# A change to a kernel

A Trainium2 kernel in raw Bass. Each change is traced through the code before it is run; then its result is given, and at the end why.

## The inputs

From the reference program:

~~~python
D_MODEL = 1024
BATCH = 1
SEQ = 512
DEPTH = 1
D_MIX = D_MODEL
M_HEADS = 4
M_HEAD_DIM = 128
D_MLSTM = M_HEADS * M_HEAD_DIM
D_GMLP = D_MIX - D_MLSTM
G_GROUPS = 4
G_DIM = D_GMLP // G_GROUPS
CHUNK = 128
CONV_K = 4
N_EXPERTS = 32
TOP_K = 4
D_FF = D_MODEL
SWIGLU_LIMIT = 7.0
SWIGLU_ALPHA = 1.702
MOE_BLOCK = 128
EPS = 1e-6
PROJ_SIZES = (D_MLSTM, D_MLSTM, D_MLSTM, D_MLSTM, M_HEADS, M_HEADS, D_GMLP, D_GMLP)
D_PROJ = sum(PROJ_SIZES)
kernel_name = "hybrid_mlstm_gmlp_moe"
_drawn_inputs = setup_inputs
def setup_inputs(seed: int = 0) -> dict:
    key = jax.random.key(seed)
    ks = jax.random.split(key, 24)
    nrm = lambda k, shape, s: jax.random.normal(k, shape, jnp.float32) * s
    L = DEPTH
    return {
        "x": nrm(ks[0], (BATCH, SEQ, D_MODEL), 1.0),
        "norm1_gain": 1.0 + nrm(ks[1], (L, D_MODEL), 0.05),
        "w_in": nrm(ks[2], (L, D_MODEL, D_PROJ), D_MODEL ** -0.5),
        "conv_qk": nrm(ks[3], (L, CONV_K, 2 * D_MLSTM), CONV_K ** -0.5),
        "b_igate": nrm(ks[4], (L, M_HEADS), 0.1),
        "b_fgate": jnp.linspace(3.0, 6.0, M_HEADS, dtype=jnp.float32)[None] + nrm(ks[5], (L, M_HEADS), 0.1),
        "mlstm_norm_gain": 1.0 + nrm(ks[6], (L, M_HEADS, M_HEAD_DIM), 0.05),
        "gmlp_ln_gain": 1.0 + nrm(ks[7], (L, D_GMLP), 0.05),
        "w_spatial": nrm(ks[8], (L, G_GROUPS, CHUNK, CHUNK), CHUNK ** -0.5),
        "b_spatial": 1.0 + nrm(ks[9], (L, G_GROUPS, CHUNK), 0.1),
        "gmlp_out_gain": 1.0 + nrm(ks[10], (L, D_GMLP), 0.05),
        "w_out": nrm(ks[11], (L, D_MIX, D_MODEL), D_MIX ** -0.5),
        "norm2_gain": 1.0 + nrm(ks[12], (L, D_MODEL), 0.05),
        "w_router": nrm(ks[13], (L, D_MODEL, N_EXPERTS), D_MODEL ** -0.5),
        "b_router": nrm(ks[14], (L, N_EXPERTS), 0.01),
        "w_up": nrm(ks[15], (L, N_EXPERTS, D_MODEL, 2 * D_FF), D_MODEL ** -0.5),
        "b_up": nrm(ks[16], (L, N_EXPERTS, 2 * D_FF), 0.02),
        "w_down": nrm(ks[17], (L, N_EXPERTS, D_FF, D_MODEL), D_FF ** -0.5),
        "b_down": nrm(ks[18], (L, N_EXPERTS, D_MODEL), 0.02),
        "final_gain": 1.0 + nrm(ks[19], (D_MODEL,), 0.05),
    }
def setup_inputs(seed=0):
    import zlib
    import numpy as np
    out = dict(_drawn_inputs(seed))
    spreads = {}
    factors = {'b_igate': 64.0, 'b_up': 6.246, 'b_down': 7.218}
    for name, (base, spread) in spreads.items():
        noise = np.random.default_rng([zlib.crc32(name.encode()), seed]).standard_normal(out[name].shape)
        drawn = base * np.exp(spread * noise) if base else spread * noise
        out[name] = __import__('jax').numpy.asarray(drawn.astype(out[name].dtype))
    for name, factor in factors.items():
        out[name] = (out[name] * factor).astype(out[name].dtype)
    return out
~~~

## The kernel

This version passes the check below. Parts that the changes do not touch are left out, as marked.

~~~python
import concourse.bass as bass
from concourse import mybir
from contextlib import ExitStack
f32 = mybir.dt.float32
f16 = mybir.dt.float16
i32 = mybir.dt.int32
u32 = mybir.dt.uint32
ALU = mybir.AluOpType
ACT = mybir.ActivationFunctionType
AXX = mybir.AxisListType.X
P = 128
T = 512
D = 1024
NT = T // P
NK = D // P
H = 4
HD = 128
DH = H * HD
NE = 32
TOPK = 4
# ... lines 21 to 26 stand in the diff
EPS = 1e-6
BIG = 3.0e38
def hybrid_layer(nc, x, norm1_gain, w_in, conv_qk, b_igate, b_fgate, mlstm_norm_gain, gmlp_ln_gain,
                 w_spatial, b_spatial, gmlp_out_gain, w_out, norm2_gain, w_router, b_router,
                 w_up, b_up, w_down, b_down, final_gain, out):
    ctx = ExitStack()
    with ctx:
        def sb(name, shape, dt=f32):
            return ctx.enter_context(nc.sbuf_tensor(name, shape, dt))
        def sem(name):
            return ctx.enter_context(nc.semaphore(name))
        def sems(name, n):
# ... lines 39 to 44 stand in the diff
        PIECE = 4096
        def up(par):
            return W[par][:, 0:2 * UPH].rearrange("p (k g h c) -> p k g h c", k=NK, g=2, h=2)
        def down(par):
            return W[par][:, 2 * UPH:3 * UPH].rearrange("p (k n) -> p k n", k=NK)
        ident = sb("ident", [P, P])
        n2g = sb("n2g", [P, NK])
        idx_tab = sb("idx_tab", [P, NBMAX], u32)
        gate_tab = sb("gate_tab", [P, NBMAX + 1])
        order_tab = sb("order_tab", [P, NE], i32)
        base_tab = sb("base_tab", [P, NE + 3], i32)
        idx_g = sb("idx_g", [P, 1], u32)
        idx_s = sb("idx_s", [P, 1], u32)
        half = sb("half", [P, H])
        misc = sb("misc", [P, 3624])
        off = [0]
        def m(n):
            off[0] += n
            return misc[:, off[0] - n:off[0]]
        xg, xT, ysb = m(QC), m(QC), m(QC)
        z = m(512)
        sg, aT = m(256), m(256)
        BIAS0 = off[0]
# ... lines 68 to 73 stand in the diff
        lng = m(DH)
        tri, maskneg = m(P), m(P)
        rowsT = m(60)
        bg = m(8)
# ... lines 78 to 83 left out
        R = W[1]
        xnT = R[:, 0:4096].rearrange("p (k t) -> p k t", k=NK)
        HT = R[:, 0:2048].rearrange("p (b k t) -> p b k t", b=2, k=NK)
        HS = R[:, 2048:4096].rearrange("p (b n) -> p b n", b=2)
# ... lines 88 to 94 stand in the diff
        sigtmp = R[:, 12312:13336].rearrange("p (b n) -> p b n", b=2)
        ug = R[:, 14360:16408].rearrange("p (c n) -> p c n", c=NT)
        vg = R[:, 16408:18456].rearrange("p (c n) -> p c n", c=NT)
        G = R[:, 18456:24576]
        xin = G[:, 0:4096].rearrange("p (c n) -> p c n", c=NT)
        cm = [G[0:H, 768 * i:768 * (i + 1)].rearrange("p (c t) -> p c t", c=NT) for i in range(2)]
        Q = G[0:H, 1536:3584].rearrange("p (q c t) -> p q c t", q=4, c=NT)
        bT = G[0:H, 3584:4096].rearrange("p (c t) -> p c t", c=NT)
# ... lines 103 to 108 stand in the diff
        negM = G[0:H, 4620:5132].rearrange("p (c t) -> p c t", c=NT)
        wr = G[:, 5136:5392].rearrange("p (k n) -> p k n", k=NK)
        rb = G[:, 5392:5424]
        wg = G[:, 5424:5488].rearrange("p (k n) -> p k n", k=NK)
        sel = G[0:H, 5608:6120].rearrange("p (h t) -> p h t", h=H)
        grp = [W[0][:, 4096 * i:4096 * (i + 1)].rearrange("p (k n) -> p k n", k=NK) for i in range(6)]
        VG, VGG, QG, KG, UG, OG = range(6)
        wo = W[0][:, UPH:2 * UPH].rearrange("p (k n) -> p k n", k=NK)
        S = W[0][:, 2 * UPH:3 * UPH]
        xres = S[:, 0:4096].rearrange("p (c n) -> p c n", c=NT)
        hcat = S[:, 4096:8192].rearrange("p (c n) -> p c n", c=NT)
        vsqj = G[:, 2056:2568]
# ... lines 121 to 127 stand in the diff
            return R[:, off[0] - n:off[0]]
        v8 = r(32).rearrange("p (c n) -> p c n", c=NT)
        i8 = r(32).bitcast(u32).rearrange("p (c n) -> p c n", c=NT)
        idxf = r(16).rearrange("p (c k) -> p c k", c=NT)
        gate = r(16).rearrange("p (c k) -> p c k", c=NT)
        gsum = r(4)
        grec = r(4)
        OH = r(512).rearrange("p (c k e) -> p c k e", c=NT, k=TOPK)
        OHD = r(512).rearrange("p (c k e) -> p c k e", c=NT, k=TOPK)
        Mk = r(128).rearrange("p (c e) -> p c e", c=NT)
# ... lines 138 to 145 stand in the diff
        stri = r(128)
        tre = r(36)
        cnt = r(8)
        cnt_i = cnt.bitcast(i32)
# ... lines 150 to 153 left out
        before = r(36)
# ... lines 155 to 161 left out
        U16 = r(256).bitcast(f16).rearrange("p (a t) -> p a t", a=16)
        UT16 = r(256).bitcast(f16).rearrange("p (a t) -> p a t", a=16)
        G16 = r(768).bitcast(f16).rearrange("p (a g) -> p a g", a=16)
        Ug = r(512).rearrange("p (a t) -> p a t", a=16)
        tok_s, gate_s = r(48).bitcast(f16)[0:BT, :], r(96)[0:BT, :]
        spread16 = r(64).bitcast(f16)[0:BT, :].rearrange("p (j t) -> p j t", j=H)
# ... lines 168 to 173 stand in the diff
        s_tile = sems("s_tile", NT)
        s_late_e, s_before, s_place, s_atp, s_order = (sem("s_late_e"), sem("s_before"), sem("s_place"), sem("s_atp"),
                                                       sem("s_order"))
        s_gb, s_gtab, s_small_tab, s_spread, s_g32 = (sem("s_gb"), sem("s_gtab"), sem("s_small_tab"), sem("s_spread"),
                                                      sem("s_g32"))
        s_rows, s_wg, s_small, s_late = sem("s_rows"), sem("s_wg"), sem("s_small"), sem("s_late")
        s_grp = sems("s_grp", 6)
        s_wo, s_xres = sem("s_wo"), sem("s_xres")
        s_const = sem("s_const")
        s_xsq, s_xs, s_xT, s_xTe = sem("s_xsq"), sem("s_xs"), sem("s_xT"), sem("s_xTe")
        s_rT, s_rTe = sem("s_rT"), sem("s_rTe")
        s_gates, s_gneg, s_gln, s_lf = sem("s_gates"), sem("s_gneg"), sem("s_gln"), sem("s_lf")
        s_btok, s_rtok, s_rbT, s_q, s_tq, s_tqe = (sem("s_btok"), sem("s_rtok"), sem("s_rbT"), sem("s_q"),
                                                  sem("s_tq"), sem("s_tqe"))
        s_proj, s_pev = sem("s_proj"), sem("s_pev")
        s_conv, s_sig, s_qk = sem("s_conv"), sem("s_sig"), sem("s_qk")
        s_vnm, s_vsq, s_vh = sem("s_vnm"), sem("s_vsq"), sem("s_vh")
        s_wspT, s_wspe, s_wspm = sem("s_wspT"), sem("s_wspe"), sem("s_wspm")
        s_sp, s_hg, s_hsq, s_hgr = sem("s_sp"), sem("s_hg"), sem("s_hsq"), sem("s_hgr")
        s_nm, s_s, s_k = sem("s_nm"), sem("s_s"), sem("s_k")
        s_at, s_e, s_wt, s_kw = sem("s_at"), sem("s_e"), sem("s_wt"), sem("s_kw")
        s_p, s_nd = sem("s_p"), sem("s_nd")
        s_xc, s_lsq, s_hm = sem("s_xc"), sem("s_lsq"), sem("s_hm")
        s_hT, s_hTe, s_out, s_h, s_h2, s_hs = (sem("s_hT"), sem("s_hTe"), sem("s_out"), sem("s_h"), sem("s_h2"),
                                              sem("s_hs"))
        s_nT, s_nTe, s_lg, s_lge = sem("s_nT"), sem("s_nTe"), sem("s_lg"), sem("s_lge")
        s_rowst = sems("s_rowst", NT)
        s_trash = sem("s_trash")
        s_rc, s_v8, s_ex = sem("s_rc"), sem("s_v8"), sem("s_ex")
# ... lines 203 to 209 stand in the diff
        m_u = sems("m_u", 4)
        m_z, m_gl, m_sg, m_lc, m_t, m_act, m_aT = (sem(n) for n in ("m_z", "m_gl", "m_sg", "m_lc", "m_t", "m_act",
# ... lines 212 to 218 stand in the diff
        def chained(eng, name):
            n = [0]
            def link(ins):
                n[0] += 1
                ins.then_inc(ch[name], 1)
                eng.wait_ge(ch[name], n[0])
# ... lines 225 to 228 left out
        def load_piece(eng, par, n, e):
            to = W[par][:, PIECE * n:PIECE * (n + 1)]
# ... lines 231 to 235 left out
        def load_bias_up(eng, par, e):
            src = b_up[0, e].rearrange("e (a j c) -> (e j) a c", j=H, c=128)
            eng.dma_start(bias_up[par][0:P:BT, :].rearrange("p (a c) -> p a c", c=128), src).then_inc(s_bu[par], 16)
        def load_bias_dn(eng, par, e):
            src = b_down[0, e].rearrange("e (j c) -> (e j) c", j=H)
            eng.dma_start(bias_dn[par][0:P:BT, :], src).then_inc(s_bd[par], 16)
        block = ctx.enter_context(nc.Block())
        @block.sync
        def _(sp):
            for c in range(NT):
                sp.dma_start(xin[:, c, :], x[0, P * c:P * (c + 1), :]).then_inc(s_tile[c], 16)
            rows = rows_src
            for r0, n, src in ((0, 8, norm1_gain[0].rearrange("(k p) -> k p", p=P)), (8, 4, mlstm_norm_gain[0]),
                               (12, 4, gmlp_out_gain[0].rearrange("(k p) -> k p", p=P)),
                               (16, 8, norm2_gain[0].rearrange("(k p) -> k p", p=P)),
                               (24, 32, conv_qk[0].rearrange("j (f p) -> (j f) p", p=P)), (56, 4, b_spatial[0])):
                sp.dma_start(rows[r0:r0 + n, :], src).then_inc(s_rows, 16)
            for slot, c0 in ((QG, 0), (KG, 512), (VG, 1024), (OG, 1536), (VGG, 2568), (UG, 2056)):
# ... lines 254 to 259 stand in the diff
            def first(par, n):
                load_piece(sp, par, n, slice(par, par + 1))
            first(0, 0)
            first(0, 1)
# ... lines 264 to 271 stand in the diff
                    first(0, 5)
                if c == NT - 1:
                    sp.wait_ge(s_out, 2 * NT)
                    first(0, 2)
                    sp.wait_ge(s_bz, 1)
                    for par in range(2):
                        load_bias_up(sp, par, slice(par, par + 1))
                        load_bias_dn(sp, par, slice(par, par + 1))
                sp.wait_ge(s_hs, c + 1)
                rows = slice(P * H * c, P * H * (c + 1))
                sp.dma_start(hres[rows, :].rearrange("(p j) n -> p (j n)", j=H), xres[:, c, :]).then_inc(s_rowst[c], 16)
                sp.dma_start(hsrow[rows, :].rearrange("(p j) n -> p (j n)", j=H), HS[:, c % 2, :])\
                    .then_inc(s_rowst[c], 16)
            first(0, 3)
            sp.wait_ge(s_lge, NT)
            first(1, 5)
            for c in range(NT):
# ... lines 289 to 295 stand in the diff
            first(1, 3)
            with sp.Fori(1, NE // 2) as i:
                for par in range(2):
                    e = bass.ts(sp.value_load(order_tab[0:1, bass.ts(2 * i + par, 1)], min_val=0, max_val=NE - 1), 1)
                    done = sp.value_load(base_tab[0:1, bass.ts(2 * i + (par - 1), 1)], min_val=1, max_val=NBMAX - 1)
                    for n in range(6):
                        sp.wait_ge((*m_u, m_yh, m_y)[n], done)
                        sp.nop(nofuse=True)
                        if n == 1:
                            sp.wait_ge(m_z, done)
                            sp.nop(nofuse=True)
                            load_bias_up(sp, par, e)
                        if n == 4:
                            sp.wait_ge(m_yb, done)
                            sp.nop(nofuse=True)
                            load_bias_dn(sp, par, e)
                        if n >= AHEAD:
                            sp.wait_ge(s_w[par][n - AHEAD], 16 * i + 16)
                        load_piece(sp, par, n, e)
# ... lines 315 to 330 stand in the diff
            link = chained(pool, "pool")
            link(pool.memset(half[:], -0.5))
            link(pool.memset(ident[:], 0.0))
            pool.affine_select(out=ident[:], in_=ident[:], compare_op=ALU.not_equal, fill=1.0, base=0,
                               pattern=[[-1, P]], channel_multiplier=1).then_inc(s_const, 1)
            link(pool.memset(tri, 1.0))
            pool.affine_select(out=tri, in_=tri, compare_op=ALU.is_ge, fill=0.0, base=0,
                               pattern=[[1, P]], channel_multiplier=-1).then_inc(s_const, 1)
            link(pool.memset(maskneg, 0.0))
            pool.affine_select(out=maskneg, in_=maskneg, compare_op=ALU.is_ge, fill=-BIG, base=0,
                               pattern=[[1, P]], channel_multiplier=-1).then_inc(s_const, 1)
            link(pool.memset(sel, 0.0))
            pool.affine_select(out=sel, in_=sel, compare_op=ALU.not_equal, fill=1.0, base=0,
                               pattern=[[-1, H], [0, P]], channel_multiplier=1).then_inc(s_const, 1)
            def rstd(col, n, done):
                link(pool.tensor_scalar(col, col, 1.0 / n, EPS, ALU.mult, ALU.add))
                pool.tensor_tensor(col, col, half[:, 0:col.shape[1]], ALU.pow).then_inc(done, 1)
            for c in range(NT):
                pool.wait_ge(s_xsq, c + 1)
                rstd(st[:, c:c + 1], D, s_xr)
            pool.wait_ge(s_wspe, 1)
            pool.affine_select(out=wspT.rearrange("p (g t) -> p g t", g=H), in_=wspT.rearrange("p (g t) -> p g t", g=H),
                               compare_op=ALU.is_ge, fill=0.0, base=0,
                               pattern=[[0, H], [1, P]], channel_multiplier=-1).then_inc(s_wspm, 1)
# ... lines 355 to 365 left out
                step(c)
            pool.wait_ge(s_p, NT * H)
            pool.wait_ge(s_hm, NT)
# ... lines 369 to 375 stand in the diff
            pool.memset(zrow, 0.0).then_inc(s_rc, 1)
            link(pool.memset(stri, 1.0))
            link(pool.affine_select(out=stri, in_=stri, compare_op=ALU.is_gt, fill=0.0, base=0,
                                    pattern=[[1, P]], channel_multiplier=-1))
            pool.tensor_copy(stri16, stri).then_inc(s_rc, 1)
            link(pool.memset(tre, 1.0))
            pool.affine_select(out=tre, in_=tre, compare_op=ALU.is_gt, fill=0.0, base=0,
                               pattern=[[1, 36]], channel_multiplier=-1).then_inc(s_rc, 1)
            for c in range(NT):
                pool.wait_ge(s_h2, c + 1)
                rstd(st[:, 40 + c:41 + c], D, s_hr)
            pool.wait_ge(s_rc, 8)
            for buf in (hres, hsrow):
                pool.dma_start(buf[T * H:NROW, :], zrow).then_inc(s_trash, 16)
# ... lines 390 to 392 left out
            pool.wait_ge(s_tab, 1)
            total = pool.value_load(base_tab[0:1, NE:NE + 1], min_val=NE, max_val=NBMAX - 1)
            def gather(g):
                pool.tensor_copy(idx_g[:], idx_tab[:, bass.ts(g, 1)]).then_inc(m_ig, 1)
                pool.wait_ge(m_ig, g + 1)
                pool.nop(nofuse=True)
                pool.indirect_dma_start(out=xg, out_offset=None, in_=hsrow,
# ... lines 400 to 429 stand in the diff
            pool.nop(nofuse=True)
            pool.memset(idx_s[:], 0).then_inc(f_ready, 1)
            for c in range(NT):
                pool.wait_ge(f_sq, c + 1)
                rstd(st_f[:, c:c + 1], D, f_r)
        @block.scalar
        def _(act):
            link = chained(act, "act")
            act.dma_start(wg, w_in[0, :, 2048:2056].rearrange("(k p) n -> p k n", p=P)).then_inc(s_wg, 16)
            act.dma_start(bg[:, 0:4], b_igate.broadcast_to([P, H])).then_inc(s_gb, 16)
            act.dma_start(bg[:, 4:8], b_fgate.broadcast_to([P, H])).then_inc(s_gb, 16)
            for c in range(NT):
                act.wait_ge(s_tile[c], 16)
                act.activation(qkT[:, 2 * c:2 * c + 2, :], xin[:, c, :].rearrange("p (a n) -> p a n", a=2), ACT.Square,
                               accum_out=st[:, c:c + 1]).then_inc(s_xsq, 1)
            act.dma_start(lng, gmlp_ln_gain.broadcast_to([P, DH])).then_inc(s_small, 16)
            act.dma_start(rb, b_router.broadcast_to([P, NE])).then_inc(s_small, 16)
# ... lines 447 to 485 left out
            def squares_vg(c):
                act.wait_ge(s_vnm, c + 1)
                after_squares()
                act.activation(vsqj, vg[:, c, :], ACT.Square, bias=st[:, 12 + c:13 + c],
                               accum_out=st[:, 16 + c:17 + c]).then_inc(s_vsq, 1)
                squares[0] = (s_vsq, c + 1)
            def squares_gating(c):
                act.wait_ge(s_hg, c + 1)
                after_squares()
                act.activation(vsqj, hcat[:, c, DH:D], ACT.Square, accum_out=st[:, 20 + c:21 + c]).then_inc(s_hsq, 1)
# ... lines 496 to 504 left out
            def squares_heads(c):
                act.wait_ge(s_xc, c + 1)
                after_squares()
                for h in range(H):
                    act.activation(vsqj[:, HD * h:HD * (h + 1)], hcat[:, c, HD * h:HD * (h + 1)], ACT.Square,
                                   accum_out=st[:, 24 + h:25 + h]).then_inc(s_lsq, 1)
                squares[0] = (s_lsq, H * (c + 1))
            def squares_h(c):
# ... lines 513 to 515 left out
                act.activation(sq1k, xres[:, c, :], ACT.Square, accum_out=st[:, 40 + c:41 + c]).then_inc(s_h2, 1)
# ... lines 517 to 528 left out
            act.activation(G32, G16, ACT.Copy).then_inc(s_g32, 1)
            act.wait_ge(s_tab, 1)
            total = act.value_load(base_tab[0:1, NE:NE + 1], min_val=NE, max_val=NBMAX - 1)
            with act.Fori(0, total) as g:
# ... lines 533 to 541 stand in the diff
            V = nc.vector
            V.memset(qkpre[:, :, 0:3], 0.0)
            link(V.memset(vaug[:, :, :, HD:HD + 1], 1.0))
            def x_norm(c):
                dve.wait_ge(s_xr, c + 1)
                V.tensor_scalar(xin[:, c, :], xin[:, c, :], st[:, c:c + 1], None, ALU.mult).then_inc(s_xs, 1)
            x_norm(0)
            for c in range(NT):
# ... lines 550 to 556 left out
                for hf in range(2):
                    i = 2 * c + hf
                    dve.wait_ge(s_xT, i + 1)
                    V.tensor_tensor(xnT[:, 4 * hf:4 * hf + 4, P * c:P * (c + 1)],
                                    B[6 + hf][:].rearrange("p (k t) -> p k t", k=4),
                                    rowsT[:, 4 * hf:4 * hf + 4].unsqueeze(2).broadcast_to([P, 4, P]), ALU.mult)\
# ... lines 563 to 565 left out
            link(V.tensor_tensor(gf, B[4][:, 0:32].rearrange("p (c n) -> p c n", c=NT),
                                 bg.unsqueeze(1).broadcast_to([P, NT, 8]), ALU.add))
            link(V.tensor_scalar(gtmp, gf[:, :, 4:8], -1.0, None, ALU.mult))
# ... lines 569 to 584 left out
            def silu(f):
                dve.wait_ge(s_sig, f + 1)
                V.scalar_tensor_tensor(qkT[:, f, :], qkT[:, f, :], 1.0 if f < 4 else HD ** -0.5,
                                       sigtmp[:, f % 2, :], ALU.mult, ALU.mult).then_inc(s_qk, 1)
# ... lines 589 to 627 left out
            def vg_mean(c):
                dve.wait_ge(s_pev, 17 + 2 * c)
                V.tensor_scalar(st[:, 12 + c:13 + c], st[:, 8 + c:9 + c], -1.0 / DH, None, ALU.mult).then_inc(s_vnm, 1)
            def vg_norm(c):
# ... lines 632 to 634 left out
                V.tensor_tensor(vg[:, c, :], vg[:, c, :], lng, ALU.mult).then_inc(s_vh, 1)
# ... lines 636 to 646 left out
            def exponents(c):
                dve.wait_ge(s_nm, c + 1)
                if c >= 2:
                    dve.wait_ge(s_wt, c - 1)
# ... lines 651 to 654 left out
            def weights(c):
                dve.wait_ge(s_e, c + 1)
                dve.wait_ge(s_s, c + 1)
                V.tensor_tensor(WT[:, c, :], AT[:, c % 2, :], B[3][:], ALU.mult).then_inc(s_wt, 1)
            def numerators(c):
                if c >= 1:
                    dve.wait_ge(s_hm, c)
                for h in range(H):
# ... lines 663 to 667 left out
                    else:
# ... lines 669 to 672 left out
                        V.tensor_tensor(ND[:, h, :], ND[:, h, :], b[:, 0:129], ALU.add).then_inc(s_nd, 1)
                dve.wait_ge(s_nd, H * (c + 1))
            def heads_norm(c):
# ... lines 676 to 683 left out
                V.tensor_tensor(hc, hc, neg.unsqueeze(2).broadcast_to([P, H, HD]), ALU.add).then_inc(s_xc, 1)
# ... lines 685 to 698 left out
            def residual(c, n):
# ... lines 700 to 703 left out
                V.tensor_tensor(xres[:, c, s], B[n][:], xres[:, c, s], ALU.add).then_inc(s_h, 1)
# ... lines 705 to 708 left out
            def second_norm(c):
# ... lines 710 to 712 left out
                if c == 0:
                    dve.wait_ge(s_n2row, 16)
# ... lines 715 to 725 left out
            def top_experts(c):
# ... lines 727 to 736 left out
                link(V.tensor_reduce(Mk[:, c, :], OH[:, c].rearrange("p k e -> p e k"), AXX, ALU.add))
# ... lines 738 to 751 left out
            for c in range(NT):
# ... lines 753 to 762 left out
                if c == 0:
                    dve.wait_ge(s_rc, 8)
                    V.tensor_copy(iota_f, iota_i)
                    V.tensor_copy(iota16, iota_i)
                    V.tensor_copy(tokm, tokm_i)
                    V.tensor_copy(spread16, ident[0:BT, 0:BT].unsqueeze(1).broadcast_to([BT, H, BT]))
                    V.tensor_copy(spread, ident[0:BT, 0:BT].unsqueeze(1).broadcast_to([BT, H, BT]))
# ... lines 770 to 776 stand in the diff
                    link(V.tensor_scalar(expb, ones, partf[:, 0:1], None, ALU.mult))
            top_experts(NT - 1)
            V.tensor_tensor(gate, v8[:, :, 0:TOPK], v8[:, :, 0:1].broadcast_to([P, NT, TOPK]), ALU.subtract)\
                .then_inc(s_v8, 1)
            dve.wait_ge(s_cnt, 1)
            link(V.tensor_scalar(cnt_i[0:NE, 1:2], B[0][0:NE, 0:1], float(BT - 1), None, ALU.add))
            link(V.tensor_scalar(cnt_i[0:NE, 2:3], cnt_i[0:NE, 1:2], 5, None, ALU.logical_shift_right))
            link(V.tensor_scalar(cnt[0:NE, 4:5], cnt_i[0:NE, 2:3], 1.0, None, ALU.max))
            link(V.tensor_scalar(late[0:NE, 0:1], cnt[0:NE, 4:5], 1.0, late[0:NE, 1:2], ALU.is_equal, ALU.mult))
            V.tensor_scalar(nbb[0:NE, P:P + NE], ones[0:NE, 0:NE], late[0:NE, 0:1], None, ALU.mult).then_inc(s_nbb, 1)
            link(V.tensor_scalar(nbb[0:NE, 0:P], ones[0:NE, :], cnt[0:NE, 4:5], None, ALU.mult))
            dve.wait_ge(s_late_e, 1)
            link(V.scalar_tensor_tensor(before[0:NE, 0:NE], B[5][0:NE, 0:NE], late[0:NE, 0:1], tre[0:NE, 0:NE],
                                        ALU.subtract, ALU.add))
# ... lines 791 to 793 left out
            link(V.scalar_tensor_tensor(pos, bbs[:, 0:NE].unsqueeze(1).broadcast_to([P, NT, NE]), float(BT),
                                        B[2][:, 0:128].rearrange("p (c e) -> p c e", c=NT), ALU.mult, ALU.add))
            link(V.tensor_tensor(OHD, OH, pos.unsqueeze(2).broadcast_to([P, NT, TOPK, NE]), ALU.mult))
            link(V.tensor_reduce(dest, OHD, AXX, ALU.add))
            desti = lo.bitcast(i32)
            link(V.tensor_copy(desti, dest))
            hii = hi.bitcast(i32)
            link(V.tensor_scalar(hii, desti, 5, None, ALU.logical_shift_right))
            link(V.tensor_scalar(desti, desti, 31, None, ALU.bitwise_and))
            V.tensor_copy(hi16, hii)
            link(V.tensor_copy(lo16, desti))
            slots = iota16[:, 0:BT].unsqueeze(1).broadcast_to([P, 16, BT])
# ... lines 806 to 813 stand in the diff
            V.tensor_scalar(behind[0:NE, 0:NE + 1], iota_f[0:NE, 0:NE + 1], late[0:NE, 2:3], None, ALU.is_gt)
            V.tensor_scalar(atp[0:NE, 0:NE], iota_f[0:NE, 0:NE], late[0:NE, 2:3], None, ALU.is_equal).then_inc(s_atp, 1)
            dve.wait_ge(s_tabs, 1)
            V.tensor_copy(tok_s, B[3][0:BT, 0:NBMAX]).then_inc(s_small_tab, 1)
            dve.wait_ge(s_order, 1)
            V.tensor_copy(base_tab[:, 0:NE + 1], B[7][:, 0:NE + 1])
            V.tensor_scalar(base_tab[:, NE + 1:NE + 2], B[7][:, NE:NE + 1], -1.0, None, ALU.add)
# ... lines 821 to 828 stand in the diff
            link(V.tensor_tensor(gate, gate, grec.unsqueeze(2).broadcast_to([P, NT, TOPK]), ALU.mult))
            V.tensor_tensor(Ug.rearrange("p (c k) t -> p c k t", c=NT), U16.rearrange("p (c k) t -> p c k t", c=NT),
                            gate.unsqueeze(3).broadcast_to([P, NT, TOPK, BT]), ALU.mult).then_inc(s_ug, 1)
            dve.wait_ge(s_tabs, 2)
            V.tensor_copy(gate_s, B[7][0:BT, 0:NBMAX]).then_inc(s_small_tab, 1)
            dve.wait_ge(s_spread, 2)
            V.tensor_copy(gate_tab[:, 1:NBMAX + 1], B[6][:, 0:NBMAX]).then_inc(s_gtab, 1)
            dve.wait_ge(s_gtab, 1)
            def block_front(g, par, lead):
                glu, lin = z[:, 0:256], z[:, 256:512]
                if lead:
                    dve.wait_ge(m_aT, g)
                dve.wait_ge(m_u[3], g + 1)
                V.tensor_tensor(z, B[0][:], bias_up[par], ALU.add).then_inc(m_z, 1)
# ... lines 843 to 846 left out
                V.scalar_tensor_tensor(lin, lin, 1.0, glu, ALU.add, ALU.mult).then_inc(m_t, 1)
                dve.wait_ge(m_t, g + 1)
                dve.wait_ge(m_sg, g + 1)
                V.tensor_tensor(glu.rearrange("p (m r i) -> p m i r", m=2, r=4),
                                lin.rearrange("p (m i r) -> p m i r", m=2, r=4),
                                sg.rearrange("p (m i r) -> p m i r", m=2, r=4), ALU.mult).then_inc(m_act, 1)
                x_turn(g + 1)
            def block_out(g, par):
                dve.wait_ge(m_y, g)
                dve.wait_ge(m_is, g)
# ... lines 857 to 863 stand in the diff
                dve.wait_ge(m_xg, 16 * g + 16)
                V.transpose(xT, xg).then_inc(m_xT, 1)
            dve.wait_ge(s_tab, 1)
            x_turn(0)
            def expert(par, i, first, last):
                dve.wait_ge(s_bu[par], 16 * i + 16)
                dve.nop(nofuse=True)
                V.stream_shuffle(bias_up[par], bias_up[par], [0] * BT).then_inc(s_buc, 1)
                dve.wait_ge(s_buc, 2 * i + (par + 1))
# ... lines 873 to 881 stand in the diff
                dve.wait_ge(s_bdc, 2 * i + (par + 1))
                dve.nop(nofuse=True)
# ... lines 884 to 891 stand in the diff
            expert(1, 0, base(1), base(2))
            with dve.Fori(1, NE // 2) as i:
# ... lines 894 to 905 stand in the diff
            def project(n, lhs, rhs, slot):
                pe.wait_ge(s_grp[slot], 16)
                if n >= 2:
# ... lines 909 to 965 left out
            def chunk_products(c):
# ... lines 967 to 972 left out
                if c >= 1:
                    pe.wait_ge(s_wt, c)
# ... lines 975 to 982 left out
            def chunk_heads(c):
                pe.wait_ge(s_wt, c + 1)
# ... lines 985 to 1058 left out
            pe.wait_ge(s_rc, 8)
# ... lines 1060 to 1072 left out
            def table(U, G, bank):
                for a in range(NT * TOPK):
                    ins = mm(B[bank][0:BT, 0:NBMAX], U[:, a, :], G[:, a, :], start=(a == 0), stop=(a == NT * TOPK - 1))
                ins.then_inc(s_tabs, 1)
            def spread_table(n, sp, small, bank):
                pe.wait_ge(s_small_tab, n)
                mm(B[bank][:, 0:NBMAX], sp.rearrange("p j t -> p (j t)"), small, start=True, stop=True)\
                    .then_inc(s_spread, 1)
            pe.wait_ge(s_ug, 1)
            table(UT16, G16, 3)
# ... lines 1083 to 1090 left out
            def block_up(g, par, before, loaded):
                pe.wait_ge(m_xT, g + 1)
                if before:
                    pe.wait_ge(m_z, g)
                for k in range(NK):
                    if loaded is not None and k % 2 == 0:
                        pe.wait_ge(s_w[par][k // 2], loaded)
                        pe.nop(nofuse=True)
                    for j in range(H):
                        ins = mm(B[0][BT * j:BT * (j + 1), :].rearrange("p (g h c) -> p g h c", g=2, h=2),
                                 xT[:, BT * k:BT * (k + 1)], up(par)[:, k, :, :, P * j:P * (j + 1)],
                                 start=(k == 0), stop=(k == NK - 1))
                    if k % 2 == 1:
                        ins.then_inc(m_u[k // 2], 1)
            def block_down(g, par, loaded):
                pe.wait_ge(m_aT, g)
                for q in range(NK):
                    if loaded is not None and q % 4 == 0:
                        pe.wait_ge(s_w[par][4 + q // 4], loaded)
                        pe.nop(nofuse=True)
                    for j in range(H):
                        ins = mm(B[5][BT * j:BT * (j + 1), 0:QC], aT[:, BT * q:BT * (q + 1)],
                                 down(par)[:, q, QC * j:QC * (j + 1)], start=(q == 0), stop=(q == NK - 1))
                    if q % 4 == 3:
                        ins.then_inc(m_yh if q == 3 else m_y, 1)
            def expert(par, i, first, last):
                lead = not isinstance(first, int)
                block_up(first, par, lead, 16 * i + 16)
                if lead:
                    block_down(first, 1 - par, 16 * i + 16 * par)
                with pe.If_lt(pe.to_reg(first + 1), pe.to_reg(last)):
                    with pe.Fori(first + 1, last) as g:
                        block_up(g, par, True, None)
                        block_down(g, par, 16 * i + 16)
            def base(e):
                return pe.value_load(base_tab[0:1, bass.ts(e, 1)], min_val=1, max_val=NBMAX - 1)
            pe.wait_ge(s_tab, 1)
            expert(0, 0, 0, base(1))
            expert(1, 0, base(1), base(2))
            with pe.Fori(1, NE // 2) as i:
                for par in range(2):
                    expert(par, i, base(2 * i + par), base(2 * i + par + 1))
            total = pe.value_load(base_tab[0:1, NE:NE + 1], min_val=NE, max_val=NBMAX - 1)
            block_down(total, 1, 16 * (NE // 2))
_INS = ["x", "norm1_gain", "w_in", "conv_qk", "b_igate", "b_fgate", "mlstm_norm_gain", "gmlp_ln_gain",
        "w_spatial", "b_spatial", "gmlp_out_gain", "w_out", "norm2_gain", "w_router", "b_router",
        "w_up", "b_up", "w_down", "b_down", "final_gain"]
_OUTS = [((1, T, D), "float32")]
# ... lines 1139 to 1155 left out
~~~

## The check

Each version is built for the chip and then run in the instruction-level simulator with its race detector on. The run must end, and the outputs must be finite and agree with the reference within bounds. A version can fail by a data race, a semaphore race, a deadlock, NaN or inf, wrong values, a read of memory that it has not written, or a refusal by the build. The simulator fills memory that was never written with NaN and refuses most reads of bytes that still belong to an earlier tile.

## Change 1, to the kernel above

~~~diff
--- before.py
+++ after.py
@@ -21,6 +21,7 @@
 BT = 32
 NBMAX = T * TOPK // BT + NE
 NROW = (T + BT) * H
+YROW = (T * TOPK + BT) * H
 QC = D // H
 LIMIT = 7.0
 ALPHA = 1.702
@@ -39,6 +40,7 @@
             return [sem(f"{name}{i}") for i in range(n)]
         hres = nc.dram_tensor("hres", (NROW, QC), f32, kind="Internal").ap()
         hsrow = nc.dram_tensor("hsrow", (NROW, QC), f32, kind="Internal").ap()
+        yrow = nc.dram_tensor("yrow", (YROW, QC), f32, kind="Internal").ap()
         WSZ = 24576
         W = [sb("W0", [P, WSZ]), sb("W1", [P, WSZ])]
         UPH = NK * 2 * 512
@@ -68,6 +70,8 @@
         bias_all = [m(512 + QC), m(512 + QC)]
         bias_up = [b[:, 0:512] for b in bias_all]
         bias_dn = [b[:, 512:512 + QC] for b in bias_all]
+        idx_y = m(NBMAX).bitcast(u32)
+        assert off[0] <= 3624
         off[0] = 0
         vaug = m(NT * H * 129).rearrange("p (c h d) -> p c h d", c=NT, h=H)
         wspT = m(DH)
@@ -88,7 +92,6 @@
         qkpre = R[:, 4096:8216].rearrange("p (f t) -> p f t", f=8)
         WT = R[:, 4096:6144].rearrange("p (c n) -> p c n", c=NT)
         kw = R[:, 6144:7680].rearrange("p (c n) -> p c n", c=3)
-        n2row = R[:, 4096:5120]
         logits = misc[:, 1024:1152].rearrange("p (c n) -> p c n", c=NT)
         qkT = R[:, 8216:12312].rearrange("p (f t) -> p f t", f=8)
         osig = R[:, 12312:14360].rearrange("p (c n) -> p c n", c=NT)
@@ -103,6 +106,7 @@
         mp = G[0:H, 4096:4101]
         Ml = G[0:H, 4104:4108]
         AT = G[:, 0:1024].rearrange("p (b n) -> p b n", b=2)
+        n2row = G[:, 0:1024]
         ND = G[:, 1024:1540].rearrange("p (h d) -> p h d", h=H)
         Cst = G[:, 1540:2056].rearrange("p (h d) -> p h d", h=H)
         hnT = G[:, 2572:4620].rearrange("p (b k t) -> p b k t", b=2, k=NK)
@@ -121,7 +125,9 @@
         sq1k = misc[:, 0:1024]
         wsp_src = ug[:, 0, :].rearrange("p (g s) -> p g s", g=H)
         rows_src = ug[0:60, 1, 0:P]
-        st_f = W[0][:, 9216:9220]
+        yfin = W[0][:, 0:16384].rearrange("p (c n) -> p c n", c=NT)
+        hfin = W[0][:, 16384:20480].rearrange("p (c n) -> p c n", c=NT)
+        grow, sqf, st_f = W[0][:, 20480:21504], W[0][:, 21504:22528], W[0][:, 22528:22532]
         off[0] = 8216
         def r(n):
             off[0] += n
@@ -138,8 +144,8 @@
         pos = r(128).rearrange("p (c e) -> p c e", c=NT)
         iota_i = r(96).bitcast(i32)
         iota_f = r(96)
-        tokm_i = r(4).bitcast(i32)
-        tokm = r(4)
+        tokm_i = r(16).bitcast(i32)
+        tokm = r(16)
         part_i = r(4).bitcast(i32)
         partf = r(4)
         ones = r(128)
@@ -168,6 +174,7 @@
         spread = r(128)[0:BT, :].rearrange("p (j t) -> p j t", j=H)
         G32 = misc[:, QC:QC + 1536].rearrange("p (a g) -> p a g", a=16)
         rowf = r(96)
+        tok_i = r(96).bitcast(i32)
         zrow = r(256)
         assert off[0] <= 14336
         B = [ctx.enter_context(nc.psum_tensor(f"B{i}", [P, 512], f32)) for i in range(8)]
@@ -203,7 +210,7 @@
         s_mk, s_cnt, s_nbb, s_bb, s_ug, s_tabs, s_tab = (sem("s_mk"), sem("s_cnt"), sem("s_nbb"), sem("s_bb"),
                                                                 sem("s_ug"), sem("s_tabs"), sem("s_tab"))
         s_w = [sems(f"s_w{par}_", 6) for par in range(2)]
-        s_n2row = sem("s_n2row")
+        s_n2row, s_ytab = sem("s_n2row"), sem("s_ytab")
         s_bu, s_bd = sems("s_bu", 2), sems("s_bd", 2)
         s_bz, s_buc, s_bdc = sem("s_bz"), sem("s_buc"), sem("s_bdc")
         m_xg, m_xT = sem("m_xg"), sem("m_xT")
@@ -212,7 +219,7 @@
                                                                    "m_aT"))
         m_yh = sem("m_yh")
         m_y, m_yb, m_ys, m_sc, m_is, m_ig = sem("m_y"), sem("m_yb"), sem("m_ys"), sem("m_sc"), sem("m_is"), sem("m_ig")
-        f_sq, f_out = sem("f_sq"), sem("f_out")
+        f_sq, f_out, f_pair, f_sum = sem("f_sq"), sem("f_out"), sem("f_pair"), sem("f_sum")
         f_ready, f_y, f_r = sem("f_ready"), sem("f_y"), sem("f_r")
         s_xr, s_vr, s_hsr, s_lr, s_hr = sem("s_xr"), sem("s_vr"), sem("s_hsr"), sem("s_lr"), sem("s_hr")
         ch = {n: sem(f"chain_{n}") for n in ("dve", "pool", "act")}
@@ -254,6 +261,8 @@
                 sp.dma_start(grp[slot], wcols(c0)).then_inc(s_grp[slot], 16)
             sp.wait_ge(s_proj, 8)
             sp.dma_start(wo, w_out[0].rearrange("(k p) n -> p k n", p=P)).then_inc(s_wo, 16)
+            sp.wait_ge(s_wt, NT)
+            sp.dma_start(n2row, norm2_gain.broadcast_to([P, D])).then_inc(s_n2row, 16)
             sp.wait_ge(s_proj, 24)
             for c in range(NT):
                 sp.dma_start(xres[:, c, :], x[0, P * c:P * (c + 1), :]).then_inc(s_xres, 16)
@@ -264,8 +273,7 @@
             sp.wait_ge(s_p, NT * H)
             sp.wait_ge(s_hm, NT)
             sp.wait_ge(s_hg, NT)
-            sp.dma_start(n2row, norm2_gain.broadcast_to([P, D])).then_inc(s_n2row, 16)
-            first(1, 4)
+            first(1, 1)
             for c in range(NT):
                 if c == NT - 2:
                     sp.wait_ge(s_hTe, 2 * NT)
@@ -289,7 +297,7 @@
                 sp.wait_ge(s_rowst[c], 32)
             first(0, 4)
             first(1, 0)
-            first(1, 1)
+            first(1, 4)
             sp.wait_ge(s_gtab, 1)
             sp.wait_ge(s_trash, 32)
             first(1, 2)
@@ -315,16 +323,19 @@
             done = sp.value_load(base_tab[0:1, NE - 1:NE], min_val=1, max_val=NBMAX - 1)
             sp.wait_ge(m_y, done)
             sp.nop(nofuse=True)
-            sp.dma_start(W[0][:, 4096:5120], final_gain.rearrange("(a n) -> a n", a=1).broadcast_to([P, D]))\
+            sp.dma_start(grow, final_gain.rearrange("(a n) -> a n", a=1).broadcast_to([P, D]))\
                 .then_inc(s_late, 16)
+            for c in range(NT):
+                rows = slice(P * H * c, P * H * (c + 1))
+                sp.dma_start(hfin[:, c, :], hres[rows, :].rearrange("(p j) n -> p (j n)", j=H)).then_inc(s_tile[c], 16)
             sp.wait_ge(f_ready, 1)
             for c in range(NT):
-                rows = slice(P * H * c, P * H * (c + 1))
-                sp.dma_start(W[0][:, D * c:D * (c + 1)], hres[rows, :].rearrange("(p j) n -> p (j n)", j=H))\
+                rows = slice(P * H * TOPK * c, P * H * TOPK * (c + 1))
+                sp.dma_start(yfin[:, c, :], yrow[rows, :].rearrange("(p r) n -> p (r n)", r=H * TOPK))\
                     .then_inc(s_tile[c], 16)
             for c in range(NT):
                 sp.wait_ge(f_y, c + 1)
-                sp.dma_start(out[0, P * c:P * (c + 1), :], W[0][:, D * c:D * (c + 1)]).then_inc(f_out, 16)
+                sp.dma_start(out[0, P * c:P * (c + 1), :], hfin[:, c, :]).then_inc(f_out, 16)
             sp.wait_ge(f_out, 16 * NT)
         @block.gpsimd
         def _(pool):
@@ -369,7 +380,8 @@
             pool.wait_ge(s_hgr, NT)
             pool.memset(misc[:, BIAS0:BIAS0 + 2 * (512 + QC)], 0.0).then_inc(s_bz, 1)
             pool.iota(iota_i, pattern=[[1, NBMAX]], base=0, channel_multiplier=0).then_inc(s_rc, 1)
-            pool.iota(tokm_i, pattern=[[H * P, NT]], base=-H * T, channel_multiplier=H).then_inc(s_rc, 1)
+            pool.iota(tokm_i, pattern=[[TOPK * P, NT], [1, TOPK]], base=-TOPK * T, channel_multiplier=TOPK)\
+                .then_inc(s_rc, 1)
             pool.iota(part_i[:, 0:1], pattern=[[0, 1]], base=0, channel_multiplier=1).then_inc(s_rc, 1)
             pool.memset(ones, 1.0).then_inc(s_rc, 1)
             pool.memset(ones16, 1.0).then_inc(s_rc, 1)
@@ -400,30 +412,33 @@
                                         in_offset=bass.IndirectOffsetOnAxis(ap=idx_g[:, 0:1], axis=0))\
                     .then_inc(m_xg, 16)
             def scatter(g):
-                pool.tensor_copy(idx_s[:], idx_tab[:, bass.ts(g, 1)]).then_inc(m_is, 1)
+                pool.tensor_copy(idx_s[:], idx_y[:, bass.ts(g, 1)]).then_inc(m_is, 1)
                 pool.wait_ge(m_is, g + 1)
                 pool.wait_ge(m_ys, g + 1)
                 pool.nop(nofuse=True)
-                pool.indirect_dma_start(out=hres, out_offset=bass.IndirectOffsetOnAxis(ap=idx_s[:, 0:1], axis=0),
-                                        in_=ysb, in_offset=None, compute_op=ALU.add).then_inc(m_sc, 16)
+                pool.indirect_dma_start(out=yrow, out_offset=bass.IndirectOffsetOnAxis(ap=idx_s[:, 0:1], axis=0),
+                                        in_=ysb, in_offset=None).then_inc(m_sc, 16)
             gather(0)
             pool.wait_ge(m_xT, 1)
             gather(1)
             pool.wait_ge(m_xT, 2)
             gather(2)
-            with pool.Fori(3, total + 1) as g:
+            pool.wait_ge(m_xT, 3)
+            gather(3)
+            pool.wait_ge(s_ytab, 1)
+            scatter(0)
+            with pool.Fori(4, total + 1) as g:
                 pool.wait_ge(m_xT, g)
                 pool.nop(nofuse=True)
                 gather(g)
+                pool.wait_ge(m_sc, 16 * (g - 3))
+                pool.nop(nofuse=True)
                 scatter(g - 3)
-                pool.wait_ge(m_sc, 16 * (g - 2))
+            for back in (2, 1):
+                g = pool.value_load(base_tab[0:1, NE + back:NE + back + 1], min_val=NE - back, max_val=NBMAX - 1 - back)
+                pool.wait_ge(m_sc, 16 * g)
                 pool.nop(nofuse=True)
-            before_final = pool.value_load(base_tab[0:1, NE + 2:NE + 3], min_val=NE - 2, max_val=NBMAX - 3)
-            scatter(before_final)
-            final = pool.value_load(base_tab[0:1, NE + 1:NE + 2], min_val=NE - 1, max_val=NBMAX - 2)
-            pool.wait_ge(m_sc, 16 * final)
-            pool.nop(nofuse=True)
-            scatter(final)
+                scatter(g)
             pool.wait_ge(m_sc, 16 * total)
             pool.nop(nofuse=True)
             pool.wait_ge(m_xg, 16 * total + 16)
@@ -533,9 +548,10 @@
                 act.wait_ge(m_gl, g + 1)
                 act.activation(sg, z[:, 0:256], ACT.Sigmoid, scale=ALPHA).then_inc(m_sg, 1)
             for c in range(NT):
-                act.wait_ge(s_tile[c], 32)
-                act.activation(W[0][:, 10240 + D * c:10240 + D * (c + 1)], W[0][:, D * c:D * (c + 1)], ACT.Square,
-                               accum_out=st_f[:, c:c + 1]).then_inc(f_sq, 1)
+                act.wait_ge(f_sum, c + 1)
+                if c >= 1:
+                    act.wait_ge(f_sq, c)
+                act.activation(sqf, hfin[:, c, :], ACT.Square, accum_out=st_f[:, c:c + 1]).then_inc(f_sq, 1)
         @block.vector
         def _(dve):
             link = chained(dve, "dve")
@@ -770,7 +786,7 @@
                     V.tensor_scalar(part_i[:, 1:2], part_i[:, 0:1], 5, None, ALU.logical_shift_right)
                     link(V.tensor_scalar(part_i[:, 2:3], part_i[:, 0:1], 31, None, ALU.bitwise_and))
                     link(V.tensor_copy(partf[:, 1:3], part_i[:, 1:3]))
-                    link(V.tensor_scalar(partf[:, 3:4], partf[:, 1:2], float(T * H), None, ALU.add))
+                    link(V.tensor_scalar(partf[:, 3:4], partf[:, 1:2], float(T * TOPK * H), None, ALU.add))
                     V.tensor_scalar(partf[:, 2:3], partf[:, 2:3], float(H), None, ALU.mult)
                     link(V.tensor_copy(partf[:, 0:1], part_i[:, 0:1]))
                     V.tensor_scalar(late[:, 1:2], partf[:, 0:1], 1.5, None, ALU.is_gt)
@@ -806,8 +822,7 @@
             blocks = iota16.unsqueeze(1).broadcast_to([P, 16, NBMAX])
             lo_b, hi_b = lo16.unsqueeze(2).broadcast_to([P, 16, BT]), hi16.unsqueeze(2).broadcast_to([P, 16, NBMAX])
             link(V.tensor_tensor(U16, slots, lo_b, ALU.is_equal))
-            V.tensor_tensor(UT16.rearrange("p (c k) t -> p c k t", c=NT), U16.rearrange("p (c k) t -> p c k t", c=NT),
-                            tokm.unsqueeze(2).unsqueeze(3).broadcast_to([P, NT, TOPK, BT]), ALU.mult)
+            V.tensor_tensor(UT16, U16, tokm.unsqueeze(2).broadcast_to([P, NT * TOPK, BT]), ALU.mult)
             V.tensor_tensor(G16, blocks, hi_b, ALU.is_equal).then_inc(s_ug, 1)
             dve.wait_ge(s_place, 1)
             link(V.tensor_copy(late[0:NE, 2:3], B[6][0:NE, 0:1]))
@@ -821,8 +836,12 @@
             V.tensor_scalar(base_tab[:, NE + 2:NE + 3], B[7][:, NE:NE + 1], -2.0, None, ALU.add)
             link(V.tensor_copy(order_tab[:], B[7][:, 64:64 + NE]))
             dve.wait_ge(s_spread, 1)
-            link(V.tensor_scalar(rowf, B[4][:, 0:NBMAX], 0.0, partf[:, 2:3], ALU.is_equal, ALU.mult))
-            V.scalar_tensor_tensor(idx_tab[:], B[4][:, 0:NBMAX], partf[:, 3:4], rowf, ALU.add, ALU.add).then_inc(s_tab, 1)
+            V.tensor_scalar(rowf, B[4][:, 0:NBMAX], 0.0, partf[:, 2:3], ALU.is_equal, ALU.mult)
+            link(V.tensor_scalar(tok_i, B[4][:, 0:NBMAX], float(T * TOPK), None, ALU.add))
+            link(V.tensor_scalar(tok_i, tok_i, 2, 2, ALU.logical_shift_right, ALU.logical_shift_left))
+            V.scalar_tensor_tensor(idx_tab[:], tok_i, partf[:, 1:2], rowf, ALU.add, ALU.add).then_inc(s_tab, 1)
+            link(V.tensor_scalar(rowf, rowf, partf[:, 3:4], None, ALU.add))
+            V.scalar_tensor_tensor(idx_y, B[4][:, 0:NBMAX], float(H), rowf, ALU.mult, ALU.add).then_inc(s_ytab, 1)
             dve.wait_ge(s_ex, 1)
             link(V.tensor_reduce(gsum, gate, AXX, ALU.add))
             link(V.reciprocal(grec, gsum))
@@ -857,7 +876,9 @@
                 V.tensor_tensor(ysb, B[5][:, 0:QC], bias_dn[par], ALU.add).then_inc(m_yb, 1)
                 dve.wait_ge(m_yb, g)
                 V.tensor_scalar(ysb, ysb, gate_tab[:, bass.ts(g, 1)], None, ALU.mult).then_inc(m_ys, 1)
-            def act_turn(g):
+            def act_turn(g, lead):
+                if lead:
+                    dve.wait_ge(m_y, g)
                 dve.wait_ge(m_act, g + 1)
                 V.transpose(aT, z[:, 0:256]).then_inc(m_aT, 1)
             def x_turn(g):
@@ -873,9 +894,9 @@
                 dve.nop(nofuse=True)
                 lead = not isinstance(first, int)
                 block_front(first, par, lead)
+                act_turn(first, lead)
                 if lead:
                     block_out(first, 1 - par)
-                act_turn(first)
                 dve.wait_ge(s_bd[par], 16 * i + 16)
                 dve.nop(nofuse=True)
                 V.stream_shuffle(bias_dn[par], bias_dn[par], [0] * BT).then_inc(s_bdc, 1)
@@ -884,8 +905,8 @@
                 with dve.If_lt(dve.to_reg(first + 1), dve.to_reg(last)):
                     with dve.Fori(first + 1, last) as g:
                         block_front(g, par, True)
+                        act_turn(g, True)
                         block_out(g, par)
-                        act_turn(g)
             def base(e):
                 return dve.value_load(base_tab[0:1, bass.ts(e, 1)], min_val=1, max_val=NBMAX - 1)
             expert(0, 0, 0, base(1))
@@ -894,12 +915,25 @@
                 for par in range(2):
                     expert(par, i, base(2 * i + par), base(2 * i + par + 1))
             block_out(dve.value_load(base_tab[0:1, NE:NE + 1], min_val=NE, max_val=NBMAX - 1), 1)
+            def sums(c):
+                dve.wait_ge(s_tile[c], 48)
+                part = [yfin[:, c, D * k:D * (k + 1)] for k in range(TOPK)]
+                V.tensor_tensor(yfin[:, c, 0:2 * D], yfin[:, c, 0:2 * D], yfin[:, c, 2 * D:4 * D], ALU.add)\
+                    .then_inc(f_pair, 1)
+                dve.wait_ge(f_pair, 2 * c + 1)
+                V.tensor_tensor(part[0], part[0], part[1], ALU.add).then_inc(f_pair, 1)
+                dve.wait_ge(f_pair, 2 * c + 2)
+                V.tensor_tensor(hfin[:, c, :], hfin[:, c, :], part[0], ALU.add).then_inc(f_sum, 1)
+            def final_norm(c):
+                dve.wait_ge(f_r, c + 1)
+                V.scalar_tensor_tensor(hfin[:, c, :], hfin[:, c, :], st_f[:, c:c + 1], grow, ALU.mult, ALU.mult)\
+                    .then_inc(f_y, 1)
+            sums(0)
             dve.wait_ge(s_late, 48)
             for c in range(NT):
-                dve.wait_ge(f_r, c + 1)
-                tile = W[0][:, D * c:D * (c + 1)]
-                V.scalar_tensor_tensor(tile, tile, st_f[:, c:c + 1], W[0][:, 4096:5120], ALU.mult, ALU.mult)\
-                    .then_inc(f_y, 1)
+                if c + 1 < NT:
+                    sums(c + 1)
+                final_norm(c)
         @block.tensor
         def _(pe):
             mm = nc.tensor.matmul
~~~

### Trace

1. Diff in order.
 - YROW = (2048+32)*4 = 8320, and a new DRAM buffer `yrow`.
 - `idx_y` (96 columns) joins the first `misc` layout.
 - `n2row` moves from R 4096:5120 to G 0:1024.
 - `yfin`, `hfin`, `grow`, `sqf`, `st_f` lie in W[0].
 - `tokm_i`/`tokm` grow to 16 columns; `tok_i` is new.
 - Semaphores `s_ytab`, `f_pair`, `f_sum` are new.
 - sp: n2row load moves behind `s_wt`; `first(1,1)` and `first(1,4)` swap places; the tail loads `grow`, `hfin`, `yfin`.
 - Pool: new iota; scatter becomes a plain write to `yrow` through `idx_y`, with a new wait pattern.
 - ACT: final squares use `sqf`.
 - DVE: index tables; `act_turn(g, lead)` now precedes `block_out`; new sums and final norm.
 - PE: `block_up` and `block_down` are untouched.

2. Space. First `misc` layout: 768+512+512 = 1792, plus 1536 = 3328, plus 96 = 3424, under 3624. The columns 3328:3424 alias `maskneg`, `rowsT` and `bg` of the second layout, which serve the early phases; `idx_y` is written only after `s_spread` 1, at the end of routing. What the unprinted aliases hold past 3412 cannot be checked. The R scratch grows by 120 columns, and its total cannot be formed.

3. `n2row` over `AT`. Can the DMA land on live AT data? The last reader is `V.tensor_tensor(WT[:, c, :], AT[:, c % 2, :], B[3][:], ...).then_inc(s_wt, 1)`, and sp waits `s_wt` NT. `first(1, 4)` covers R 16384:20480, including n2row at 18456:19480, and now follows all `s_rowst[c]` 32 waits, so every HS tile made with n2row has been stored. `first(1, 1)` covers 4096:8192, holding WT and kw, and follows `s_p` NT*H. The xres loads now wait for `s_wt` NT; the residual loop order is in omitted lines, but the visible c == 0 body waits `s_rc` 8, which already needs all of `s_p` and `s_hm`. No fault is shown.

4. Index values. tokm = 4*tok + k - 2048, range -2048..-1, exact in fp16. With B[4] = that value, tok_i = 4*tok + k; shifting right and left by 2 gives 4*tok; adding j gives the hsrow row. An empty slot gives 2048 + j + 4t, at most 2175, inside NROW 2176. idx_y = 4*B[4] + 8192 + j = 4*(4*tok+k) + j; empty gives 8192 + j + 4t, at most 8319, inside 8320. `yfin` reads 16 rows per token, column k*1024 + 256j: the layouts agree. Rows past 8192 are never read. The values hold.

5. `rowf` is read by the idx_tab instruction and then rewritten in place with no wait. The Trainium skill's VectorE page warns only that a read after write is unsafe; this one is a write after a read. The first `rowf` write is followed by the linked `tok_i` write on the same strict FIFO engine before it is read. The read after the first `rowf` write closes; the rewrite in place likely passes.

6. Pool loop. Does `ysb` or `idx_s` get overwritten under a running scatter? Before the loop: gather(3), scatter(0), m_is = 1. Trip g=4: wait m_sc 16, scatter(1), m_is = 2 afterwards. DVE `block_out(2)` waits `m_is` 2, which follows m_sc 16. A middle trip g=20: m_sc 272 (scatters 0..16), then scatter(17). Last trip g=total scatters total-3; the tail does total-2 and total-1 after m_sc 16*(total-2) and 16*(total-1). All guarded. gather(3) waits m_xT 3, raised by `x_turn(2)` inside `block_front(1)`, before `block_out(1)` needs m_is 1, so no cycle forms.

7. `aT` after the reorder. `act_turn(g, True)` waits `m_y` g, the end of the matmuls for block g-1, and then overwrites aT. At g=1, m_y 1 comes from PE `block_down(1)`, which needs only m_aT 1. Ordered, and free of a cycle.

8. B[5] after the reorder. What keeps PE from writing block g into B[5] while DVE still reads block g-1? The read is `V.tensor_tensor(ysb, B[5][:, 0:QC], bias_dn[par], ALU.add).then_inc(m_yb, 1)` in `block_out(g)`. The write is `mm(B[5][BT * j:BT * (j + 1), 0:QC], ...)` in `block_down(g+1)`, whose only non-weight wait is `pe.wait_ge(m_aT, g)` with the call's argument, i.e. m_aT >= g+1. Formerly `act_turn(g)` raised m_aT to g+1 after `block_out(g)` had passed `dve.wait_ge(m_yb, g)`, so m_aT carried that order. Now `act_turn(g, True)` stands first.

9. By hand for g=1 in a multi-block expert. DVE: `block_front(1)` sets m_z 2 and m_xT 3; `act_turn(1)` sets m_aT 2; only then does `block_out(1)` wait m_y 1 and m_is 1 and read B[5]. PE: `block_up(2)` needs m_xT 3 and m_z 2, both already set; `block_down(2)` needs m_aT 2, already set. It starts its four column groups in B[5] over all 128 partitions. Nothing on this path waits m_yb 1 or m_ys 1.

10. Could another wait supply the edge? Inside one expert `loaded` is None for `block_up` and an old count for `block_down`. At an expert change, sp's `m_yb` wait gates only the bias load; the piece loads wait m_u, m_yh and m_y, all PE counts. PE waits on no pool semaphore here. Middle case g=20: m_aT 21 precedes block_out(20), and block_down(21) needs just 21. The last pair is alike: `block_out(total)` follows `act_turn(total-1)` and the final `block_down(total)` raises the m_y it needs, but `block_out(total-1)` still competes with that `block_down(total)`. Every lead block has the hole. The intervening block_up usually gives DVE time, yet that is duration and not an order. The Trainium skill's PSUM page demands a semaphore by bank and quadrant between engines and says the hardware does not arbitrate.

11. Tail. s_tile[c] reaches 16+16+16 = 48 before `sums(c)`; f_pair goes 2c+1, 2c+2; f_sum gates ACT; `sqf` reuse waits f_sq c; f_r gates the norm; s_late 48 covers `grow`. `yfin` loads wait f_ready, which follows all scatters. Nothing found.

12. Weighing: indices, scatter pacing, aT and the tail hold. The unordered B[5] read against the next block's matmul write exists on every schedule, though the overlap itself depends on timing. The forecast is a data race on PSUM bank B[5].

Verdict before the run: it fails with a data race (chance of passing: 8 in 100).

### Result

The version failed with a data race.

~~~text
PsumBankConflict: PSUM bank conflict (core 0): PE WRITE(B5) and the earlier DVE READ(B5) both use PSUM bank 5, partitions 0-31, and nothing orders them: the earlier instruction is DVE instruction #380 and engine PE is only synchronized with DVE instructions through #379.
Prior Instruction I-1572 : DVE TensorTensor wait:S[m_is]>=R[DVE_DVE_expert_fori_1543_i_snap_1546] out=[dt.float32@misc_set+512:[[3624, 128], [1, 256]]] in=[dt.float32@B5_set:[[512, 128], [1, 256]], dt.float32@misc_set+2304:[[3624, 128], [1, 256]]] op=AluOpType.add  update:S[m_yb]++1
Current Instruction I-2825 :  PE Matmult out=[dt.float32@B5_set:[[512, 32], [1, 256]]] in=[dt.float32@W0_set+16384:[[24576, 128], [1, 256]], dt.float32@misc_set+1536:[[3624, 128], [1, 32]]] start_tensor_calc=True stop_tensor_calc=False tile_size=(128, 32) tile_position=(0, 0) 
~~~

## Trying a fix

Steps 8 to 10 found this fault. The prior instruction, DVE TensorTensor I-1572, is the bias add of `block_out`; I-2825 is the `start=True` matmul of the next `block_down`. PE knows DVE only through #379, because `m_aT` now rises before #380 reads B5; PE needs `m_yb` itself.

~~~diff
--- before.py
+++ after.py
@@ -1139,4 +1139,5 @@
             def block_down(g, par, loaded):
                 pe.wait_ge(m_aT, g)
+                pe.wait_ge(m_yb, g - 1)
                 for q in range(NK):
                     if loaded is not None and q % 4 == 0:
~~~

`block_down(g)` overwrites what `block_out(g-1)` reads, and that read raises `m_yb` to g-1. The first call waits for 0, and the lead and final calls count alike. `block_out(g-1)` needs only `m_y` g-1 and `m_is` g-1; the latter's `gather(g+1)`, where there is one, needs `m_xT` g+1 from `block_front(g-1)`, so no cycle forms. A fault in the unrun tail or the extra register value for `g - 1` remains the risk, and both look small. Chance of passing: 86 in 100.

The patched version ran through, but was refused by a rule of the check.

~~~text
negative_wait: it waits on a semaphore against a negative constant, or a register that may be negative, for which a chip waits for ever: leave such a wait out: ['PE_tmp_2929', 'PE_tmp_3139', 'PE_tmp_3334', 'PE_tmp_3472']
~~~

### A second try, on top of the first

The first cause stood: the B5 conflict is gone and the run ended. The patch fell short in the form of its wait. The message names four PE registers that may be negative. `pe.wait_ge(m_yb, g - 1)` is traced eight times: three lead calls, the final call and four loop calls. The four names most likely belong to the lead and final calls, whose `g` comes straight from `value_load`; the spacing of their numbers suits that, but the message does not say so. The smallest `g` is 1, so the count itself never falls below 0. A repair has to keep the edge and wait on no register that may be negative. Raising `m_yb` once before block 1 makes it g after `block_out(g-1)`, so PE can wait for `g`. The two other printed waits on `m_yb`, in sp and in `block_out`, must then each count one more. Waiting for `m_z` instead would hang the final call, which has no `block_front(total)`.

~~~diff
--- before.py
+++ after.py
@@ -315,5 +315,5 @@
                             load_bias_up(sp, par, e)
                         if n == 4:
-                            sp.wait_ge(m_yb, done)
+                            sp.wait_ge(m_yb, done + 1)
                             sp.nop(nofuse=True)
                             load_bias_dn(sp, par, e)
@@ -832,5 +832,5 @@
             V.tensor_copy(tok_s, B[3][0:BT, 0:NBMAX]).then_inc(s_small_tab, 1)
             dve.wait_ge(s_order, 1)
-            V.tensor_copy(base_tab[:, 0:NE + 1], B[7][:, 0:NE + 1])
+            V.tensor_copy(base_tab[:, 0:NE + 1], B[7][:, 0:NE + 1]).then_inc(m_yb, 1)
             V.tensor_scalar(base_tab[:, NE + 1:NE + 2], B[7][:, NE:NE + 1], -1.0, None, ALU.add)
             V.tensor_scalar(base_tab[:, NE + 2:NE + 3], B[7][:, NE:NE + 1], -2.0, None, ALU.add)
@@ -875,5 +875,5 @@
                 dve.wait_ge(m_is, g)
                 V.tensor_tensor(ysb, B[5][:, 0:QC], bias_dn[par], ALU.add).then_inc(m_yb, 1)
-                dve.wait_ge(m_yb, g)
+                dve.wait_ge(m_yb, g + 1)
                 V.tensor_scalar(ysb, ysb, gate_tab[:, bass.ts(g, 1)], None, ALU.mult).then_inc(m_ys, 1)
             def act_turn(g, lead):
@@ -1139,5 +1139,5 @@
             def block_down(g, par, loaded):
                 pe.wait_ge(m_aT, g)
-                pe.wait_ge(m_yb, g - 1)
+                pe.wait_ge(m_yb, g)
                 for q in range(NK):
                     if loaded is not None and q % 4 == 0:
~~~

No wait subtracts any more, and every PE count is at least 1. `block_down(1)` passes on the early increment, and `block_down(g)` still needs `block_out(g-1)`. The increment of `block_out(g)` follows the counted ones, since DVE waits for each. The early one sits on a routing copy that completes before any block starts. The risk is a further wait on `m_yb` in lines not printed, which would now pass one block early; none is expected. Chance of passing: 91 in 100.

The patched version passed the check.

The patched version passed; it was not run on a chip. The patch cures the fault: PE now waits for the B[5] read itself. It keeps the early `act_turn` and gives up only the freedom to start `block_down` before that read. The early increment and the shifted waits in sp and `block_out` were run together. The second try's "No wait subtracts any more" holds for the waits on `m_yb` alone: `pool.wait_ge(m_sc, 16 * (g - 3))` still subtracts and was not refused, so what the check forbids is a register that may be negative, not a subtraction. Which calls owned the four refused registers stays unproven, as does the try's expectation that unprinted lines hold no further `m_yb` wait.

## Why change 1 failed

The rule is that two engines on one PSUM bank and quadrant need a semaphore between their accesses. It comes from the check's message and the Trainium skill's PSUM page. Before the change `m_aT` gave that order, because `act_turn(g)` stood behind `block_out(g)` and its `dve.wait_ge(m_yb, g)`.

By that page the hardware does not arbitrate, and an overlap raises PSUM_COLLISION and mostly gives the colliding reader wrong data.

The second refusal has its own rule: a wait must not compare against a register that may be negative, for which the check's message says a chip waits for ever.

The trace in hindsight. The forecast before the first run was right. Steps 8 and 9 decided it. The first try's forecast called the extra register value for `g - 1` a small risk, and that value is what the check refused.

Step 10, "sp's `m_yb` wait gates only the bias load": on sp that wait at n == 4 also precedes `load_piece` for pieces 4 and 5, so s_w carries it on to PE. But `done` is `base(2i+par-1)`, an earlier expert's boundary, so the missing edge stays missing.

Step 7, "which needs only m_aT 1": it also waits s_w for pieces 4 and 5.

Step 3 rested partly on omitted residual lines, and step 2 left unprinted aliases open. The patched version passes without touching either, which settles both for the simulator.

To carry over. When a signalling instruction is moved ahead of a PSUM access on its own engine, list every wait on that semaphore elsewhere and check whether it was also the only proof that the access had finished before another engine next touches the same bank and quadrant.
